# A change to a kernel

A Trainium2 kernel in Tile. Each change is traced through the code before it is run; then its result is given, and at the end why.

## The inputs

From the reference program:

~~~python
D_MODEL = 1024
BATCH = 1
SEQ = 2048
DEPTH = 1
CHUNK = 64
HEAD_DIM = 64
SGU_BLOCK = 128
A_GROUPS = 4
A_WIDTH = A_GROUPS * HEAD_DIM
B_HEADS = 6
B_WIDTH = B_HEADS * HEAD_DIM
DECAY_LORA = 64
AAA_LORA = 64
MV_LORA = 32
C_HEADS = 6
C_WIDTH = C_HEADS * HEAD_DIM
LEFT_CHUNKS = 8
BAND = (LEFT_CHUNKS + 1) * CHUNK
REL_CLIP = 256
MIX_WIDTH = A_WIDTH + B_WIDTH + C_WIDTH
A_COLS = 3 * A_WIDTH
B_SHIFT_COLS = 3 * B_WIDTH + DECAY_LORA + AAA_LORA
B_COLS = B_SHIFT_COLS + B_WIDTH
C_COLS = 4 * C_WIDTH
PROJ_COLS = A_COLS + B_COLS + C_COLS
DEEPNORM_ALPHA = (2 * DEPTH) ** 0.25
DEEPNORM_BETA = (8 * DEPTH) ** -0.25
LN_EPS = 1e-5
GN_EPS = 64e-5
kernel_name = 'hybrid_sgu_rwkv7_chunkattn_deepnorm'
_first_inputs = setup_inputs
_narrow_inputs = setup_inputs
~~~

The reference program's inputs, by name, type and shape:

~~~text
x: float32 [1, 2048, 1024]
c: float32 [1, 1024]
w_ada: float32 [1, 1024, 3072]
b_ada: float32 [1, 3072]
w_in: float32 [1, 1024, 3968]
sgu_ln_g: float32 [1, 256]
sgu_ln_b: float32 [1, 256]
w_spatial: float32 [1, 4, 128, 128]
b_spatial: float32 [1, 4, 128]
mu_shift: float32 [1, 1280]
w_decay0: float32 [1, 384]
w_decay2: float32 [1, 64, 384]
a0: float32 [1, 384]
a2: float32 [1, 64, 384]
k_k: float32 [1, 384]
k_a: float32 [1, 384]
r_k: float32 [1, 6, 64]
lnx_g: float32 [1, 384]
lnx_b: float32 [1, 384]
v0: float32 [0, 384]
v1: float32 [0, 384, 32]
v2: float32 [0, 32, 384]
rel_bias: float32 [1, 6, 513]
w_out: float32 [1, 1024, 1024]
ln_g: float32 [1, 1024]
ln_b: float32 [1, 1024]
~~~

## The kernel

This version passes the check below. Parts that the changes do not touch are left out, as marked.

~~~python
import math
from contextlib import ExitStack
import concourse.bass as bass
import concourse.tile as tile
from concourse import mybir
from concourse._compat import with_exitstack
F32 = mybir.dt.float32
F32R = mybir.dt.float32r
AF = mybir.ActivationFunctionType
ALU = mybir.AluOpType
AX = mybir.AxisListType
T = 2048
D = 1024
KT = 8
U = 512
NU = T // U
HALF = 2
C = 64
NOSYNC = mybir.DependencyInfo(mybir.DependencyClass.NoSync, mybir.DependencyReason.DATA)
NC8 = U // C
NKEY = 640
HPO = 2000
L1, L2, L3 = 1.2, 1.4, 1.6
LQ, LS, LT4, LT1 = 2.6, 1.4, 1.2, 1.0
EHALF = 0.6065306597126334 / 2
ALPHA = 2.0 ** 0.25
G_U, G_V, G_G = 0, 2, 4
G_R, G_K, G_VB, G_LO, G_GB = 6, 9, 12, 15, 16
G_Q, G_KC, G_VC, G_GC = 19, 22, 25, 28
P_C, P_BADA, P_MULO = 0, 8, 32
P_PAIR, N_PAIR = 33, 10
P_SGU = P_PAIR + 3 * N_PAIR
NPV = P_SGU + 4
K_ID, K_CENT, K_ONES, K_MASK, K_WM, K_B2, K_T0 = 0, 128, 256, 384, 512, 640, 642
NCST = 642
@with_exitstack
def kernel_body(
    ctx: ExitStack, tc: tile.TileContext,
    x: bass.AP, wada: bass.AP, win: bass.AP, wout: bass.AP, pv: bass.AP,
    cst: bass.AP, lora: bass.AP, wst: bass.AP, bsb: bass.AP, btab: bass.AP,
    lng: bass.AP, lnb: bass.AP, out: bass.AP,
):
    nc = tc.nc
    PE, V, A, G, SP = nc.tensor, nc.vector, nc.scalar, nc.gpsimd, nc.sync
    pool = ctx.enter_context(tc.tile_pool(name="sb", bufs=1))
    psum = ctx.enter_context(tc.tile_pool(name="ps", bufs=1, space=bass.MemoryType.PSUM))
    dram = ctx.enter_context(tc.tile_pool(name="dr", bufs=1, space=bass.MemoryType.DRAM))
    cnt = [0]
    def sb(shape, tag, bufs=1, dt=F32):
        cnt[0] += 1
        return pool.tile(shape, dt, tag=tag, bufs=bufs, name=f"{tag}_{cnt[0]}")
    def ps(tag, bufs, shape=(128, 512)):
        cnt[0] += 1
        return psum.tile(list(shape), F32, tag=tag, bufs=bufs, name=f"{tag}_{cnt[0]}")
    def pj():
        return ps("pj", 2)
    def at():
        return ps("at", 1)
    def rw():
        return ps("rw", 1)
    def rwp():
        return ps("rwp", 1)
    clk = [0.0]
    last_pe = [None]
    def in_order(ins, t):
        if last_pe[0] is not None:
            tc.add_manual_dep(ins, last_pe[0], NOSYNC, reason="order of the tensor engine")
        last_pe[0] = ins.name
        clk[0] += t
    def mm(o, l, r, start=True, stop=True):
        n = math.prod(r.shape[1:])
        i = PE.matmul(o, l, r, start=start, stop=stop)
        in_order(i.ins, n * (0.000417 if r.dtype == F32R else 0.00167))
    def tr(o, i, idn):
        x = PE.transpose(o, i, idn)
        in_order(x.ins, 0.00084 * i.shape[0])
    def after(t):
        return clk[0] + t
    pvt = sb([128, NPV], "pvt")
    SP.dma_start(pvt, pv)
    kc = sb([128, NCST], "kc")
    SP.dma_start(kc, cst[:, 0:NCST])
    ident = kc[:, K_ID:K_ID + 128]
    cent = kc[:, K_CENT:K_CENT + 128]
    ones_b = kc[:, K_ONES:K_ONES + 128]
# ... lines 86 to 88 left out
    thc = sb([128, 8], "thc")
    A.activation(thc, pvt[:, P_C:P_C + 8], AF.Tanh, scale=0.5)
    sc = sb([128, 8], "sc")
    V.scalar_tensor_tensor(sc, thc, 1.0, pvt[:, P_C:P_C + 8], ALU.add, ALU.mult)
    V.tensor_scalar(sc, sc, 0.5, None, ALU.mult)
    mod = sb([128, 24], "mod")
    ones1 = sb([128, 1], "ones1")
    G.memset(ones1, 1.0)
    def mod_acc(w):
        acc = sb([128, 128], "macc", bufs=2)
        V.tensor_scalar(acc, w[:, 0, :], sc[:, 0:1], None, ALU.mult)
        for k in range(1, KT):
            V.scalar_tensor_tensor(acc, w[:, k, :], sc[:, k:k + 1], acc, ALU.mult, ALU.add)
        return acc
    def mod_col(b, w, on_pe=False, acc=None):
        pm = pj()
        if on_pe:
            for k in range(KT):
                mm(pm[:, 0:1], w[:, k, :], sc[:, k:k + 1], k == 0, k == KT - 1)
        else:
            mm(pm[:, 0:1], acc or mod_acc(w), ones1)
        bias = pvt[:, P_BADA + b:P_BADA + b + 1]
        if b < 8:
            V.tensor_tensor(mod[:, b:b + 1], pm[:, 0:1], bias, ALU.add)
        else:
            V.scalar_tensor_tensor(mod[:, b:b + 1], pm[:, 0:1], 1.0, bias, ALU.add, ALU.add)
    slots = [("wl", 2), ("wl", 2), ("wh", 2), ("wh", 2), ("ns", 1), ("ar", 1), ("bk", 1), ("bt", 1),
             ("sv", 1), ("sav", 1), ("lr", 1), ("lr", 1), ("wl", 2), ("wl", 2), ("wh", 2), ("wh", 2)]
    xq0 = []
    def x_first(k0, n, tag, bufs):
        xq = sb([128, 4, 128 * n], tag, bufs=bufs)
        SP.dma_start(xq, x[0:U, k0 * 128:(k0 + n) * 128].rearrange("(i p) d -> p i d", p=128))
        for j in range(n):
            xq0.append(xq[:, :, j * 128:(j + 1) * 128])
    def h_tile(k, xk, h):
        pt = pj()
        for i in range(4):
            tr(pt[:, i * 128:(i + 1) * 128], xk[:, i, :], ident)
        hi = sb([128, U], f"hh{k}", dt=F32R)
        lo = sb([128, U], f"hl{k}", dt=F32R)
        h32 = sb([128, U], "h32", bufs=2)
        A.activation(h32, pt, AF.Identity, bias=mod[:, k:k + 1], scale=mod[:, 8 + k:9 + k])
        V.tensor_copy(hi, h32)
        V.tensor_tensor(lo, h32, hi.bitcast(F32), ALU.subtract)
        h[0].append(hi)
        h[1].append(lo)
    h0 = ([], [])
    for n in range(16):
        b = (n // 2) + 8 * (n % 2)
        tag, bufs = slots[n]
        if tag != "lr":
            w = sb([128, KT, 128], tag, bufs=bufs)
        elif n == 10:
            w2 = sb([128, 2, KT, 128], tag, bufs=bufs)
            w = w2[:, 0]
        else:
            w = w2[:, 1]
        SP.dma_start(w, wada[b])
        if n in (0, 4):
            x_first(n // 2, 2, "gb", 2)
        elif n in (7, 9, 11, 13):
            x_first((n + 1) // 2, 1, "gate" if n < 10 else "gateb", 2)
        mod_col(b, w, n % 3 == 2)
        if n % 2:
            h_tile(n // 2, xq0[n // 2], h0)
    omu = sb([128, 40], "omu")
    V.tensor_scalar(omu[:, 0:34], pvt[:, P_MULO:P_MULO + 34], -1.0, 1.0, ALU.mult, ALU.add)
    hp = sb([128, 3, 6], "hp")
    for p in range(3):
        b = P_PAIR + p * N_PAIR
        V.tensor_scalar(hp[:, p, 0:1], pvt[:, b + 3:b + 4], 0.5, None, ALU.mult)
        V.tensor_scalar(hp[:, p, 1:2], pvt[:, b + 4:b + 5], 0.5, None, ALU.mult)
        V.tensor_scalar(hp[:, p, 2:3], pvt[:, b + 5:b + 6], 0.5, None, ALU.mult)
        V.tensor_scalar(hp[:, p, 3:4], pvt[:, b + 5:b + 6], -1.0, None, ALU.mult)
        V.tensor_scalar(hp[:, p, 4:5], pvt[:, b + 6:b + 7], 0.5, None, ALU.mult)
        V.tensor_scalar(hp[:, p, 5:6], pvt[:, b + 6:b + 7], -0.5, 1.0, ALU.mult, ALU.add)
    lora_t = sb([128, 384], "lora")
    SP.dma_start(lora_t, lora)
    smask = sb([128, U], "smask")
    G.memset(smask, 1.0)
# ... lines 169 to 174 left out
    kcar = [dram.tile([128, U], F32, tag=f"kcar{p}", name=f"kcar{p}") for p in range(3)]
    vcar = [dram.tile([128, U], F32, tag=f"vcar{p}", name=f"vcar{p}") for p in range(3)]
    ydr = [[dram.tile([128, U], F32, tag=f"y{m}_{u}", name=f"y{m}_{u}") for u in range(NU)] for m in range(KT)]
    done = set()
    held = {}
    def room(tag, bufs):
        return held.get(tag, 0) < bufs
    def take(tag):
        held[tag] = held.get(tag, 0) + 1
    def free(*tags):
        for t in tags:
            held[t] -= 1
    def until(*keys):
        while not all(k in done for k in keys):
            yield None
    def next_h(u):
        h = ([], [])
        xq = []
        def step(k):
            if k % 2 == 0:
                xq[:] = [sb([128, 4, 256], "wr", bufs=2)]
                SP.dma_start(xq[0], x[u * U:(u + 1) * U, k * 128:(k + 2) * 128].rearrange("(i p) d -> p i d", p=128))
            h_tile(k, xq[0][:, :, (k % 2) * 128:(k % 2 + 1) * 128], h)
            if k == KT - 1:
                hcur[:] = [h]
        return step
    hcur = [h0]
    def split_w(src):
        wr = sb([128, KT, 128], "wr", bufs=2)
        SP.dma_start(wr, src)
        wl = sb([128, KT, 128], "wl", bufs=2, dt=F32R)
        wh = sb([128, KT, 128], "wh", bufs=2, dt=F32R)
        G.tensor_scalar(wh, wr, 1.0, 1.0, ALU.mult, ALU.mult)
        G.tensor_tensor(wl, wr, wh.bitcast(F32), ALU.subtract)
        return wh, wl
    def proj(g, evac, key, tag=None, bufs=1, then=None):
        while tag and not room(tag, bufs):
            yield None
        if tag:
            take(tag)
        hh, hl = hcur[0]
        wh, wl = split_w(win[g])
        pt = pj()
        for k in range(KT):
            mm(pt, wh[:, k, :], hh[k], k == 0, False)
            mm(pt, wh[:, k, :], hl[k], False, False)
            mm(pt, wl[:, k, :], hh[k], False, k == KT - 1)
            if then:
                then(k)
            if k < KT - 1:
                yield clk[0]
        got[key] = evac(pt)
        while accs:
            b, acc = accs.pop(0)
            mod_col(b, None, acc=acc)
        ready[key] = after(1.5)
        done.add(key)
        yield clk[0]
    got, ready = {}, {}
    def need(*keys):
        yield from until(*keys)
        yield max(ready[k] for k in keys)
    def mixer(slot, mucol, tag, bufs):
        def ev(pt):
            m = pvt[:, mucol:mucol + 1]
            o = sb([128, U], tag, bufs=bufs)
            A.activation(o, pt, AF.Copy, scale=omu[:, mucol - P_MULO:mucol - P_MULO + 1])
            V.scalar_tensor_tensor(o[:, 1:U], pt[:, 0:U - 1], m, o[:, 1:U], ALU.mult, ALU.add)
            V.scalar_tensor_tensor(o[:, 0:1], lastc[:, slot:slot + 1], m, o[:, 0:1], ALU.mult, ALU.add)
            V.tensor_copy(lastc[:, slot:slot + 1], pt[:, U - 1:U])
            return o
        return ev
    def gater(tag, bufs):
        def ev(pt):
            o = sb([128, U], tag, bufs=bufs)
            A.activation(o, pt, AF.Tanh, scale=0.5)
            V.scalar_tensor_tensor(o, o, 1.0, pt, ALU.add, ALU.mult)
            return o
        return ev
    def copier(tag, bufs, scale=1.0):
        def ev(pt):
            o = sb([128, U], tag, bufs=bufs)
            A.activation(o, pt, AF.Copy, scale=scale)
            return o
        return ev
    def spread(cols, pt, tag, bufs=1):
        big = sb([128, 4, 2, 64], tag, bufs=bufs)
        V.tensor_copy(big, cols.rearrange("p (i h) -> p i h", h=2).unsqueeze(3).to_broadcast([128, 4, 2, 64]))
        for i in range(4):
            tr(pt[:, i * 128:(i + 1) * 128], big[:, i].rearrange("p h d -> p (h d)"), ident)
        return pt
    def store_y(m, u, o):
        SP.dma_start(ydr[m][u], o)
        done.add(("y", m, u))
    HS = [slice(0, 64), slice(64, 128)]
    OS = [slice(64, 128), slice(0, 64)]
    c3 = lambda ap: ap.rearrange("p (c t) -> p c t", t=C)
    def rwkv_prep(p, u, before):
        yield after(1.5)
        yield from need(("lo", u), ("k", p, u), ("r", p, u), ("v", p, u))
        lo, k, r, v = (got[n] for n in (("lo", u), ("k", p, u), ("r", p, u), ("v", p, u)))
        b = P_PAIR + p * N_PAIR
        col = lambda i: pvt[:, b + i:b + i + 1]
# ... lines 278 to 282 left out
        A.activation(thz, pz, AF.Tanh, bias=hcol(0), scale=0.5)
# ... lines 284 to 287 left out
        A.activation(tha, pa, AF.Tanh, bias=hcol(1), scale=0.5)
        V.tensor_scalar(thz, thz, 1.0, None, ALU.add)
        ls = sb([128, U], "rc", bufs=2)
# ... lines 291 to 297 left out
        A.activation(e2, ls, AF.Exp, scale=EHALF)
        sq = sb([128, U], "rc", bufs=2)
        A.activation(sq, k, AF.Square, scale=col(5))
        yield after(3.5)
        pn = rwp()
        for i in range(4):
            mm(pn[:, 2 * i:2 * i + 2], sq[:, i * 128:(i + 1) * 128], bo2)
        rn = sb([128, 8], "rn", bufs=2)
# ... lines 306 to 308 left out
        prn = spread(rn, rwp(), "rd")
# ... lines 310 to 314 left out
        t2 = sb([128, U], "rc", bufs=2)
# ... lines 316 to 319 left out
        gb = sb([128, NC8, 2, C], "gb", bufs=2)
        for c0 in range(0, NC8, 4):
# ... lines 322 to 332 left out
        nd = dram.tile([4, NC8, 32, 32], F32, tag="nd", bufs=2, name=f"nd_{p}_{u}")
        td = dram.tile([32, 32, 32], F32, tag="td", bufs=2, name=f"td_{p}_{u}")
# ... lines 335 to 343 left out
        A.activation(kf, tha, AF.Identity, bias=hcol(5), scale=hcol(4))
# ... lines 345 to 347 left out
        rk = sb([128, U], "rc", bufs=2)
# ... lines 349 to 352 left out
        bon = sb([128, U], "bon", bufs=2)
# ... lines 354 to 360 left out
        p, u, gb, ns, ti, td = (s[n] for n in ("p", "u", "gb", "ns", "ti", "td"))
# ... lines 362 to 403 left out
    def rwkv_late(s):
        bk, ar, gb, v = s["bk"], s["ar"], s["gb"], s["v"]
        lr = sb([128, NC8, 2, 2, C], "lr")
        def lr_part(h, c0):
            A.copy(lr[HS[h], c0:c0 + 4, h], ar[HS[h], c0:c0 + 4])
        lr_part(0, 0)
        lr_part(1, 0)
        for c0 in range(0, NC8, 4):
# ... lines 412 to 424 left out
        for h in range(2):
            q = HS[h]
            yield after(1.6)
            lr_part(h, 4)
            pt = rwp()
            for c in range(NC8):
                tr(pt[:, c * C:(c + 1) * C], bk[q, c].rearrange("p s t -> p (s t)"), ident[q, q])
            if h == 0:
                A.copy(bt[:, 0].rearrange("p c t -> p (c t)"), pt)
            else:
                A.copy(bt[0:64, 1].rearrange("p c t -> p (c t)"), pt[64:128])
                A.copy(bt[64:128, 1].rearrange("p c t -> p (c t)"), pt[0:64])
        sv = sb([128, 2, NC8, C], "sv")
        sav = sb([128, 2, NC8, C], "sav")
        yield after(1.3)
        pv_ps = rwp()
        for i in range(4):
            mm(pv_ps[:, i * 128:(i + 1) * 128], v[:, i * 128:(i + 1) * 128], cent)
        pv4 = pv_ps.rearrange("p (i h d) -> p i h d", i=4, h=2)
        for h in range(2):
            o = OS[h]
            for e in range(2):
                A.copy(sv[o, h].rearrange("p (i e) d -> p i e d", e=2)[:, :, e, :], pv4[64 * e:64 * e + 64, :, h, :])
            G.tensor_copy(sav[o, h], sv[o, h])
        free("bv_in")
        s.update(lr=lr, bt=bt, sv=sv, sav=sav, late=after(1.5))
    def rwkv_chain(s):
        p, lr, bt, sv, sav, tt, pend = (s[n] for n in ("p", "lr", "bt", "sv", "sav", "tt", "pend"))
        gb = s["gb"]
        yield max(s["at"], s["late"])
        for h in range(2):
            V.tensor_copy(sv[HS[h], h, 0, :], state[p][HS[h]])
        yield after(1.0)
        py = rw()
        s["py"] = py
        for c in range(NC8):
            pr1 = ps("rc", 1)
            sp = sb([128, C], "sp", bufs=2)
            for h in range(2):
                q = HS[h]
                mm(pr1[q, 0:64], lr[:, c, h, 0, :], sv[:, h, c, :])
                A.activation(sp[q], sv[q, h, c, :], AF.Copy, scale=pend[q, c:c + 1])
            rhs = sb([128, C], "rhs", bufs=2)
            V.tensor_copy(rhs, pr1[:, 0:64])
            yield after(L1)
            for h in range(2):
                mm(pr1[HS[h], 64:128], tt[HS[h], c, :], rhs[HS[h]])
            for h in range(2):
                V.tensor_copy(sav[HS[h], h, c, :], pr1[HS[h], 64:128])
            yield after(L2)
            for h in range(2):
                mm(pr1[HS[h], 128:192], bt[:, h, c, :], sav[:, h, c, :])
            for h in range(2):
                q = HS[h]
                dst = sv[q, h, c + 1, :] if c + 1 < NC8 else state[p][q]
                V.scalar_tensor_tensor(dst, pr1[q, 128:192], pend[q, c:c + 1], sp[q], ALU.mult, ALU.add)
            for h in range(2):
                q = HS[h]
                mm(py[q, c * C:(c + 1) * C], sv[:, h, c, :], lr[:, c, h, 1, :], True, False)
                mm(py[q, c * C:(c + 1) * C], sav[q, h, c, :], gb[q, c, 1, :], False, True)
            yield after(L3)
    def rwkv_post(s):
        p, u, py, bon = (s[n] for n in ("p", "u", "py", "bon"))
        yield from need(("gb", p, u))
        gs = got["gb", p, u]
        b = P_PAIR + p * N_PAIR
        col = lambda i: pvt[:, b + i:b + i + 1]
        yg = sb([128, U], "pg")
        A.activation(yg, py, AF.Copy, scale=col(8))
        sq = sb([128, U], "pq")
        A.activation(sq, py, AF.Square)
        yield after(3.0)
        pn = rw()
        for i in range(4):
            mm(pn[:, 2 * i:2 * i + 2], sq[:, i * 128:(i + 1) * 128], bo2)
        rn = sb([128, 8], "rn2", bufs=2)
        rsq(rn, pn[:, 0:8], 1.0 / 64, 64e-5)
        yield after(5.0)
        prn = spread(rn, rw(), "pq")
        V.tensor_tensor(yg, yg, prn, ALU.mult)
        V.scalar_tensor_tensor(yg, yg, col(9), bon, ALU.add, ALU.add)
        V.scalar_tensor_tensor(gs, yg, 0.5, gs, ALU.mult, ALU.mult)
        store_y(2 + p, u, gs)
        free("gateb")
    half_m = sb([128, 8], "half_m")
    G.memset(half_m, -0.5)
    def rsq(o, src, mul, eps):
        V.tensor_scalar(o, src, mul, eps, ALU.mult, ALU.add)
        G.tensor_tensor(o, o, half_m[:, 0:o.shape[1]], ALU.pow)
    def attn_unit(p, u):
        keys = [(n, p, u) for n in ("ck", "cv", "cq", "cg")]
        bias = []
        for hh in range(2):
            bias.append(sb([128, NKEY], "bias", bufs=2))
            SP.dma_start(bias[hh], btab[2 * p + hh])
        yield from need(*keys)
        k, v, q, gs = (got[n] for n in keys)
        pt = at()
        for i in range(4):
            tr(pt[:, i * 128:(i + 1) * 128], v[:, i * 128:(i + 1) * 128], ident)
        vt = sb([128, 4, 128], "vt", bufs=3)
        A.copy(vt.rearrange("p i d -> p (i d)"), pt)
        kp = None
        if u > 0:
            kp = sb([128, U], "ck_in", bufs=3), sb([128, 4, 128], "vt", bufs=3)
            SP.dma_start(kp[0], kcar[p])
            SP.dma_start(kp[1].rearrange("p i d -> p (i d)"), vcar[p])
        if u < NU - 1:
            SP.dma_start(kcar[p], k)
            SP.dma_start(vcar[p], vt.rearrange("p i d -> p (i d)"))
        rs = sb([128, 8], "rs", bufs=2)
        def blocks(i):
            b = [(kp, j) for j in range(i, 4)] if u > 0 else []
            return b + [((k, vt), j) for j in range(0, i + 1)]
        def scores(i, h):
            bl = blocks(i)
            nb = len(bl)
            off = 128 * (5 - nb)
            qq = slice(64 * h, 64 * h + 64)
            s = ps("sc", 1, (128, NKEY))
            n = 0
            while n < nb:
                src, j = bl[n]
                m = 1
                while n + m < nb and bl[n + m][0][0] is src[0] and (n + m) < 4:
                    m += 1
                if n >= 4:
                    m = nb - n
                mm(s[:, n * 128:(n + m) * 128], q[qq, i * 128:(i + 1) * 128], src[0][qq, j * 128:(j + m) * 128])
                n += m
            pe = sb([128, NKEY], "pexp", bufs=2)
            nm = sb([128, 2], "nm", bufs=4)
            V.tensor_tensor_reduce(pe[:, 0:nb * 128], s[:, 0:nb * 128], bias[h][:, off:NKEY], -1.0, 3e38,
                                   ALU.add, ALU.min, nm[:, 0:1])
            A.activation(pe[:, 0:nb * 128], pe[:, 0:nb * 128], AF.Exp, bias=nm[:, 0:1], scale=-1.0,
                         accum_out=rs[:, 2 * i + h:2 * i + h + 1])
            return pe
        yield after(0.5)
        steps = [(i, h) for i in range(4) for h in range(2)]
        pe, t_pe = scores(0, 0), after(LQ)
        pts = []
        for n, (i, h) in enumerate(steps):
            bl = blocks(i)
            nb = len(bl)
            yield after(LS)
            if n < 7:
                nxt, t_nxt = scores(*steps[n + 1]), after(LQ)
            yield t_pe
            pT = sb([128, 5, 128], "pT", bufs=2)
            for n0 in range(0, nb, 4):
                m = min(4, nb - n0)
                if n0:
                    yield after(LT4)
                pt = at()
                for b in range(m):
                    tr(pt[:, b * 128:(b + 1) * 128], pe[:, (n0 + b) * 128:(n0 + b + 1) * 128], ident)
                dst = pT[:, n0:n0 + m, :].rearrange("p n q -> p (n q)")
                if m == 4:
                    A.copy(dst, pt[:, 0:m * 128])
                else:
                    V.tensor_copy(dst, pt[:, 0:m * 128])
            pts.append(pT)
            pe, t_pe = nxt, t_nxt
            if h == 0:
                continue
            yield after(LT1)
            po = at()
            for b in range(nb):
                src, j = bl[b]
                for hh in range(2):
                    mm(po[64 * hh:64 * hh + 64, 0:128], src[1][:, j, 64 * hh:64 * hh + 64], pts[hh][:, b, :], b == 0, b == nb - 1)
            pts = []
            gi = gs[:, i * 128:(i + 1) * 128]
            V.scalar_tensor_tensor(gi, po[:, 0:128], 0.5, gi, ALU.mult, ALU.mult)
        ri = sb([128, 8], "ri", bufs=2)
        V.reciprocal(ri, rs)
        yield after(1.5)
        pri = spread(ri, at(), "tmp", 2)
        V.tensor_tensor(gs, gs, pri, ALU.mult)
        store_y(5 + p, u, gs)
        free("ck_in", "cv_in", "cq_in", "gate")
    def sgu_unit(j, u):
        keys = [(n, j, u) for n in ("av", "au", "ag")]
        yield from need(*keys)
        v, uu_t, gs = (got[n] for n in keys)
        pt = at()
        for i in range(4):
            mm(pt[:, i * 128:(i + 1) * 128], v[:, i * 128:(i + 1) * 128], cent)
        sq = sb([128, U], "tmp", bufs=2)
        A.activation(sq, pt, AF.Square)
        rn = sb([128, 8], "rna", bufs=2)
        V.tensor_reduce(rn, sq.rearrange("p (n d) -> p n d", d=64), AX.X, ALU.add)
        rsq(rn, rn, 1.0 / 64, 1e-5)
        vn = sb([128, 4, 2, 64], "tmp", bufs=2)
        V.tensor_tensor(vn.rearrange("p i g d -> p (i g) d"), pt.rearrange("p (n d) -> p n d", d=64),
                        rn.unsqueeze(2).to_broadcast([128, 8, 64]), ALU.mult)
        yield after(7.0)
        pt = at()
        for i in range(4):
            for g in range(2):
                mm(pt[64 * g:64 * g + 64, i * 128:(i + 1) * 128], vn[:, i, g, :], wsm[:, 2 * j + g, :])
        s = sb([128, U], "tmp", bufs=2)
        V.scalar_tensor_tensor(s.rearrange("p (i t) -> p i t", i=4), pt.rearrange("p (i t) -> p i t", i=4),
                               pvt[:, P_SGU + j:P_SGU + j + 1],
                               bst[:, j, :].unsqueeze(1).to_broadcast([128, 4, 128]), ALU.mult, ALU.add)
        G.tensor_tensor(s, s, uu_t, ALU.mult)
# ... lines 631 to 649 left out
    def gate_cols(b0):
        for b in (b0, b0 + 1):
            w = sb([128, KT, 128], "wr", bufs=2)
            SP.dma_start(w, wada[b])
            acc = mod_acc(w)
            accs.append((b, acc))
# ... lines 656 to 660 left out
            def lo_ev(pt):
                lo = mixer(0, P_MULO, "lo", 2)(pt)
                A.activation(lo[0:64], lo[0:64], AF.Tanh)
                return lo
# ... lines 665 to 685 left out
    ORDER = [["B0", "C0", "B1", "C1", "A0", "B2", "C2", "A1"]] * 3 + [["B0", "C0", "B1", "C1", "B2", "A0", "C2", "A1"]]
    uorder = [(int(w[1]), u) for u in range(NU) for w in ORDER[u] if w[0] == "B"]
    def prepare():
        for n, (p, u) in enumerate(uorder):
            if n > 1:
                yield from until(("post",) + uorder[n - 2])
            yield from rwkv_prep(p, u, uorder[n - 1] if n else None)
            if n:
                yield from until(("chain",) + uorder[n - 1])
            yield from rwkv_late(unit[p, u])
            done.add(("late", p, u))
    def solves():
        for p, u in uorder:
            yield from until(("sent", p, u))
            yield from rwkv_solve(unit[p, u])
            done.add(("solved", p, u))
    def chains():
        for p, u in uorder:
            yield from until(("late", p, u), ("solved", p, u))
            yield from rwkv_chain(unit[p, u])
            done.add(("chain", p, u))
            yield from rwkv_post(unit[p, u])
            done.add(("post", p, u))
    def mixers():
        for u in range(NU):
            for w in ORDER[u]:
                if w[0] == "C":
                    yield from attn_unit(int(w[1]), u)
                elif w[0] == "A":
                    yield from sgu_unit(int(w[1]), u)
        done.add("mixed")
# ... lines 717 to 742 left out
    def split_out(n, k2, homes):
        wr = sb([128, 2, U], "wr", bufs=2)
        SP.dma_start(wr, wout[:, k2:k2 + 2, n * 512:(n + 1) * 512])
        for k in (k2, k2 + 1):
            hi, lw = homes[2 * k], homes[2 * k + 1]
            A.copy(hi, wr[:, k - k2, :])
            (V if k % 2 else G).tensor_tensor(lw, wr[:, k - k2, :], hi.bitcast(F32), ALU.subtract)
            wo[n, k] = hi, lw
    g1 = []
    def early_out():
        yield from until(("late",) + uorder[-1], ("solved",) + uorder[-1])
        g1.append(sb([128, D], "ns"))
        for n0 in range(2):
# ... lines 756 to 762 left out
        homes = []
        for tag, bufs in (("bk", 1), ("gb", 2)):
            t = sb([128, 2, U], tag, bufs=bufs, dt=F32R)
            homes += [t[:, 0], t[:, 1]]
        for tag, bufs in (("bk_in", 2), ("br_in", 2), ("bv_in", 2), ("rc", 2), ("ra", 1), ("rb", 1), ("rd", 1), ("e1", 1)):
            homes += [sb([128, U], tag, bufs=bufs, dt=F32R) for _ in range(bufs)]
        for k2 in range(0, KT, 2):
# ... lines 770 to 772 left out
    def outputs():
        yield from projections()
        homes = []
        for k in range(KT):
            homes += [sb([128, U], f"hh{k}", dt=F32R), sb([128, U], f"hl{k}", dt=F32R)]
        yield from until("wo1")
        for k2 in range(0, KT, 2):
            split_out(0, k2, homes)
        lng_t, lnb_t = [], []
        open_t = []
        def matmuls(t, order):
            u, i = t // 4, t % 4
            yield from until(*[("y", m, u) for m in range(KT)])
            yr = sb([128, KT, 128], "wr", bufs=2)
            for k in range(KT):
                SP.dma_start(yr[:, k, :], ydr[k][u][:, i * 128:(i + 1) * 128])
            yh = sb([128, KT, 128], "wh", bufs=2, dt=F32R)
            yl = sb([128, KT, 128], "wl", bufs=2, dt=F32R)
            V.tensor_copy(yh, yr)
            V.tensor_tensor(yl, yr, yh.bitcast(F32), ALU.subtract)
            if t < 2:
                xt = [sb([128, 512], "lo" if t else "h32", bufs=2) for _ in range(2)]
            else:
                xt = [sb([128, 512], tag, bufs=3) for tag in ("ck_in", "vt")]
            stt = sb([128, 2, 6], "bns", bufs=2)
            row = slice(t * 128, (t + 1) * 128)
            for n in range(2):
                SP.dma_start(xt[n], x[row, n * 512:(n + 1) * 512])
            open_t.append((row, xt, stt))
            yield clk[0]
            for n in order:
                cs = slice(n * 512, (n + 1) * 512)
                pt = pj()
                for k in range(KT):
                    woh, wol = wo[n, k]
                    mm(pt, yh[:, k, :], woh, k == 0, False)
                    mm(pt, yh[:, k, :], wol, False, False)
                    mm(pt, yl[:, k, :], woh, False, k == KT - 1)
                    yield clk[0]
                V.tensor_tensor(pt, pt, g1[0][:, cs], ALU.mult)
                V.scalar_tensor_tensor(xt[n], xt[n], ALPHA, pt, ALU.mult, ALU.add)
                V.bn_stats(stt[:, n, :], xt[n])
        def finish():
            row, xt, stt = open_t.pop(0)
            mv = sb([128, 2], "mv", bufs=2)
            V.bn_aggr(mv, stt.rearrange("p a b -> p (a b)"))
            rstd = sb([128, 2], "rstd", bufs=2)
            rsq(rstd[:, 0:1], mv[:, 1:2], 1.0, 1e-5)
            V.scalar_tensor_tensor(rstd[:, 1:2], mv[:, 0:1], -1.0, rstd[:, 0:1], ALU.mult, ALU.mult)
            for n in range(2):
                cs = slice(n * 512, (n + 1) * 512)
                A.activation(xt[n], xt[n], AF.Identity, bias=rstd[:, 1:2], scale=rstd[:, 0:1])
                V.tensor_tensor(xt[n], xt[n], lng_t[n], ALU.mult)
                G.tensor_tensor(xt[n], xt[n], lnb_t[0][:, cs], ALU.add)
                SP.dma_start(out[row, cs], xt[n])
        for t in range(T // 128):
            yield from matmuls(t, (1, 0))
            if t == 1:
                yield from until("mixed")
                lnb_t.append(sb([128, D], "ar"))
                SP.dma_start(lnb_t[0], lnb.partition_broadcast(128))
                for n in range(2):
                    lng_t.append(sb([128, 512], "cq_in", bufs=2))
                    SP.dma_start(lng_t[n], lng[n * 512:(n + 1) * 512].partition_broadcast(128))
                finish()
            if t:
                finish()
    drive([(chains(), 3 * HPO), (solves(), 2 * HPO), (prepare(), HPO), (mixers(), 0), (early_out(), 0), (outputs(), 0)])
def _layout(inp):
    import numpy as np
    f = lambda n: np.asarray(inp[n])
    x = f("x")[0]
    wada = np.ascontiguousarray(f("w_ada")[0].reshape(8, 128, 24, 128).transpose(2, 1, 0, 3))
    win = np.ascontiguousarray(f("w_in")[0].reshape(8, 128, 31, 128).transpose(2, 1, 0, 3))
    wout = np.ascontiguousarray(f("w_out")[0].reshape(8, 128, 1024).transpose(1, 0, 2))
    pv = np.zeros((128, NPV), np.float32)
    pv[:, P_C:P_C + 8] = f("c")[0].reshape(8, 128).T
    pv[:, P_BADA:P_BADA + 24] = f("b_ada")[0].reshape(24, 128).T
    mu = f("mu_shift")[0]
    pv[:, P_MULO] = mu[1152:1280]
    for p in range(3):
        s = slice(128 * p, 128 * p + 128)
        cols = [mu[0:384][s], mu[384:768][s], mu[768:1152][s]]
        cols += [f(n)[0].reshape(-1)[s] for n in ("w_decay0", "a0", "k_k", "k_a", "r_k", "lnx_g", "lnx_b")]
        for i, cc in enumerate(cols):
            pv[:, P_PAIR + p * N_PAIR + i] = cc
    for j in range(2):
        s = slice(128 * j, 128 * j + 128)
        pv[:, P_SGU + j] = f("sgu_ln_g")[0][s]
        pv[:, P_SGU + 2 + j] = f("sgu_ln_b")[0][s]
    cst = np.zeros((128, NCST + 256), np.float32)
    i = np.arange(128)
    same = (i[:, None] // 64) == (i[None, :] // 64)
    cst[:, K_ID:K_ID + 128] = np.eye(128)
    cst[:, K_CENT:K_CENT + 128] = np.eye(128) - same / 64.0
    cst[:, K_ONES:K_ONES + 128] = same
    sidx, tidx = i[:, None] % 64, np.arange(64)[None, :]
    cst[:, K_MASK:K_MASK + 64] = sidx < tidx
    cst[:, K_MASK + 64:K_MASK + 128] = sidx <= tidx
    cst[:, K_WM:K_WM + 128] = i[:, None] <= i[None, :]
    t0 = np.zeros((128, 8, 32), np.float32)
    for pp in range(128):
        for j in range(8):
            t0[pp, j, (pp // 32) * 8 + j] = 1.0
    cst[:, K_T0:K_T0 + 256] = t0.reshape(128, 256)
    cst[:64, K_B2] = 1.0
    cst[64:, K_B2 + 1] = 1.0
    lora = np.concatenate([f("w_decay2")[0], f("a2")[0]], axis=0)
    wst = np.ascontiguousarray(f("w_spatial")[0].transpose(2, 0, 1))
    bsb = np.ascontiguousarray(np.repeat(f("b_spatial")[0], 64, axis=0).reshape(2, 128, 128).transpose(1, 0, 2))
    qi, ki = np.arange(128)[:, None], np.arange(640)[None, :]
    idx = np.clip(qi + 512 - ki, -256, 256) + 256
    dead = ((qi < 64) & (ki >= 576)) | ((qi >= 64) & (ki < 64))
    btab = np.ascontiguousarray(np.where(dead[None], np.float32(-1e30), f("rel_bias")[0][:, idx]))
    return dict(x=x, wada=wada, win=win, wout=wout, pv=pv, cst=cst, lora=lora, wst=wst, bsb=bsb, btab=btab,
                lng=f("ln_g")[0], lnb=f("ln_b")[0])
_INS = ["x", "wada", "win", "wout", "pv", "cst", "lora", "wst", "bsb", "btab", "lng", "lnb"]
def kernel(**inputs):
    import numpy as _np
    import concourse.bacc as _bacc
    import concourse.tile as _tile
    from concourse.bass_utils import run_bass_kernel_spmd as _run
    nc = _bacc.Bacc("TRN2", target_bir_lowering=False, num_devices=1)
    laid = _layout(inputs)
    arrays, args = {}, []
    for name in _INS:
        a = _np.ascontiguousarray(laid[name])
        arrays[f"in_{name}_dram"] = a
        args.append(nc.dram_tensor(f"in_{name}_dram", a.shape, mybir.dt.from_np(a.dtype), kind="ExternalInput").ap())
    args.append(nc.dram_tensor("out_0_dram", (T, D), F32, kind="ExternalOutput").ap())
    with _tile.TileContext(nc, schedule_with_timeline_sim=True) as tc:
        kernel_body(tc, *args)
    r = _run(nc, [arrays], core_ids=[0])
    return r.results[0]["out_0_dram"].reshape(1, T, D)
~~~

## The check

Each version is built for the chip and then run in the instruction-level simulator with its race detector on. The run must end, and the outputs must be finite and agree with the reference within bounds. A version can fail by a data race, a semaphore race, a deadlock, NaN or inf, wrong values, a read of memory that it has not written, or a refusal by the build. The simulator fills memory that was never written with NaN and refuses most reads of bytes that still belong to an earlier tile. Tile gives a tile its slot at its first write; tiles of one tag take their slots in the order in which the code first writes them, while other ready work may be reordered; a deadlock over slots is found when the kernel is built. The race detector takes semaphore waits and drains, with what follows from them, as order. Queue order serves between TensorE's matmuls and transposes, except in the row-tile case below; on another engine it does not order a compute instruction's write after an earlier compute instruction's read, whatever the distance. It also counts as data races, when nothing orders them, two engines on one PSUM bank and 32-partition quadrant, reads included; two matmuls from different row tiles of one tiling mode into one bank and quadrant; and two Pool instructions in which different Q7 cores both read or both write the same 16 partitions, the cores being counted from each operand's start partition. A wait on an engine's compute instruction covers its earlier compute instructions. Most reads of SBUF or PSUM bytes last written under another tensor's name are refused, padding included.

## Change 1, to the kernel above

~~~diff
--- before.py
+++ after.py
@@ -19,6 +19,7 @@
 NOSYNC = mybir.DependencyInfo(mybir.DependencyClass.NoSync, mybir.DependencyReason.DATA)
 NC8 = U // C
 NKEY = 640
+SYNC = mybir.DependencyInfo(mybir.DependencyClass.Sync, mybir.DependencyReason.DATA)
 HPO = 2000
 L1, L2, L3 = 1.2, 1.4, 1.6
 LQ, LS, LT4, LT1 = 2.6, 1.4, 1.2, 1.0
@@ -36,7 +37,7 @@
 @with_exitstack
 def kernel_body(
     ctx: ExitStack, tc: tile.TileContext,
-    x: bass.AP, wada: bass.AP, win: bass.AP, wout: bass.AP, pv: bass.AP,
+    x: bass.AP, xt: bass.AP, wada: bass.AP, win: bass.AP, wout: bass.AP, pv: bass.AP,
     cst: bass.AP, lora: bass.AP, wst: bass.AP, bsb: bass.AP, btab: bass.AP,
     lng: bass.AP, lnb: bass.AP, out: bass.AP,
 ):
@@ -56,8 +57,6 @@
         return ps("pj", 2)
     def at():
         return ps("at", 1)
-    def rw():
-        return ps("rw", 1)
     def rwp():
         return ps("rwp", 1)
     clk = [0.0]
@@ -71,6 +70,7 @@
         n = math.prod(r.shape[1:])
         i = PE.matmul(o, l, r, start=start, stop=stop)
         in_order(i.ins, n * (0.000417 if r.dtype == F32R else 0.00167))
+        return i.ins
     def tr(o, i, idn):
         x = PE.transpose(o, i, idn)
         in_order(x.ins, 0.00084 * i.shape[0])
@@ -114,20 +114,12 @@
             V.scalar_tensor_tensor(mod[:, b:b + 1], pm[:, 0:1], 1.0, bias, ALU.add, ALU.add)
     slots = [("wl", 2), ("wl", 2), ("wh", 2), ("wh", 2), ("ns", 1), ("ar", 1), ("bk", 1), ("bt", 1),
              ("sv", 1), ("sav", 1), ("lr", 1), ("lr", 1), ("wl", 2), ("wl", 2), ("wh", 2), ("wh", 2)]
-    xq0 = []
-    def x_first(k0, n, tag, bufs):
-        xq = sb([128, 4, 128 * n], tag, bufs=bufs)
-        SP.dma_start(xq, x[0:U, k0 * 128:(k0 + n) * 128].rearrange("(i p) d -> p i d", p=128))
-        for j in range(n):
-            xq0.append(xq[:, :, j * 128:(j + 1) * 128])
-    def h_tile(k, xk, h):
-        pt = pj()
-        for i in range(4):
-            tr(pt[:, i * 128:(i + 1) * 128], xk[:, i, :], ident)
+    def h_tile(k, u, h):
+        h32 = sb([128, U], "h32", bufs=2)
+        SP.dma_start(h32, xt[k * 128:(k + 1) * 128, u * U:(u + 1) * U])
         hi = sb([128, U], f"hh{k}", dt=F32R)
         lo = sb([128, U], f"hl{k}", dt=F32R)
-        h32 = sb([128, U], "h32", bufs=2)
-        A.activation(h32, pt, AF.Identity, bias=mod[:, k:k + 1], scale=mod[:, 8 + k:9 + k])
+        A.activation(h32, h32, AF.Identity, bias=mod[:, k:k + 1], scale=mod[:, 8 + k:9 + k])
         V.tensor_copy(hi, h32)
         V.tensor_tensor(lo, h32, hi.bitcast(F32), ALU.subtract)
         h[0].append(hi)
@@ -144,13 +136,9 @@
         else:
             w = w2[:, 1]
         SP.dma_start(w, wada[b])
-        if n in (0, 4):
-            x_first(n // 2, 2, "gb", 2)
-        elif n in (7, 9, 11, 13):
-            x_first((n + 1) // 2, 1, "gate" if n < 10 else "gateb", 2)
         mod_col(b, w, n % 3 == 2)
         if n % 2:
-            h_tile(n // 2, xq0[n // 2], h0)
+            h_tile(n // 2, 0, h0)
     omu = sb([128, 40], "omu")
     V.tensor_scalar(omu[:, 0:34], pvt[:, P_MULO:P_MULO + 34], -1.0, 1.0, ALU.mult, ALU.add)
     hp = sb([128, 3, 6], "hp")
@@ -189,12 +177,8 @@
             yield None
     def next_h(u):
         h = ([], [])
-        xq = []
         def step(k):
-            if k % 2 == 0:
-                xq[:] = [sb([128, 4, 256], "wr", bufs=2)]
-                SP.dma_start(xq[0], x[u * U:(u + 1) * U, k * 128:(k + 2) * 128].rearrange("(i p) d -> p i d", p=128))
-            h_tile(k, xq[0][:, :, (k % 2) * 128:(k % 2 + 1) * 128], h)
+            h_tile(k, u, h)
             if k == KT - 1:
                 hcur[:] = [h]
         return step
@@ -455,10 +439,26 @@
         for h in range(2):
             V.tensor_copy(sv[HS[h], h, 0, :], state[p][HS[h]])
         yield after(1.0)
-        py = rw()
-        s["py"] = py
+        b = P_PAIR + p * N_PAIR
+        yg = sb([128, U], "pg")
+        sq = sb([128, U], "pq")
+        def outputs(c, pr1):
+            for h in range(2):
+                q = HS[h]
+                o = pr1[q, 256 + (c % 4) * C:256 + (c % 4 + 1) * C]
+                mm(o, sv[:, h, c, :], lr[:, c, h, 1, :], True, False)
+                mm(o, sav[q, h, c, :], gb[q, c, 1, :], False, True)
+            if c % 4 == 3:
+                cs = slice((c - 3) * C, (c + 1) * C)
+                A.activation(yg[:, cs], pr1[:, 256:512], AF.Copy, scale=pvt[:, b + 8:b + 9])
+                A.activation(sq[:, cs], pr1[:, 256:512], AF.Square)
         for c in range(NC8):
-            pr1 = ps("rc", 1)
+            if c:
+                outputs(c - 1, pr1)
+                if c % 4 == 0:
+                    yield after(L3)
+            if c % 4 == 0:
+                pr1 = ps("rc", 1)
             sp = sb([128, C], "sp", bufs=2)
             for h in range(2):
                 q = HS[h]
@@ -478,29 +478,23 @@
                 q = HS[h]
                 dst = sv[q, h, c + 1, :] if c + 1 < NC8 else state[p][q]
                 V.scalar_tensor_tensor(dst, pr1[q, 128:192], pend[q, c:c + 1], sp[q], ALU.mult, ALU.add)
-            for h in range(2):
-                q = HS[h]
-                mm(py[q, c * C:(c + 1) * C], sv[:, h, c, :], lr[:, c, h, 1, :], True, False)
-                mm(py[q, c * C:(c + 1) * C], sav[q, h, c, :], gb[q, c, 1, :], False, True)
             yield after(L3)
+        outputs(NC8 - 1, pr1)
+        s.update(yg=yg, sq=sq)
     def rwkv_post(s):
-        p, u, py, bon = (s[n] for n in ("p", "u", "py", "bon"))
+        p, u, yg, sq, bon = (s[n] for n in ("p", "u", "yg", "sq", "bon"))
         yield from need(("gb", p, u))
         gs = got["gb", p, u]
         b = P_PAIR + p * N_PAIR
         col = lambda i: pvt[:, b + i:b + i + 1]
-        yg = sb([128, U], "pg")
-        A.activation(yg, py, AF.Copy, scale=col(8))
-        sq = sb([128, U], "pq")
-        A.activation(sq, py, AF.Square)
         yield after(3.0)
-        pn = rw()
+        pn = rwp()
         for i in range(4):
             mm(pn[:, 2 * i:2 * i + 2], sq[:, i * 128:(i + 1) * 128], bo2)
         rn = sb([128, 8], "rn2", bufs=2)
         rsq(rn, pn[:, 0:8], 1.0 / 64, 64e-5)
         yield after(5.0)
-        prn = spread(rn, rw(), "pq")
+        prn = spread(rn, rwp(), "pq")
         V.tensor_tensor(yg, yg, prn, ALU.mult)
         V.scalar_tensor_tensor(yg, yg, col(9), bon, ALU.add, ALU.add)
         V.scalar_tensor_tensor(gs, yg, 0.5, gs, ALU.mult, ALU.mult)
@@ -536,64 +530,84 @@
         def blocks(i):
             b = [(kp, j) for j in range(i, 4)] if u > 0 else []
             return b + [((k, vt), j) for j in range(0, i + 1)]
-        def scores(i, h):
+        def scores(i):
             bl = blocks(i)
             nb = len(bl)
+            s = ps("sc", 1, (128, 1536))
+            seg = ([], [])
+            for h in range(2):
+                base = 0 if not h else 1536 - nb * 128
+                cuts = [4] if not h else [nb - 4]
+                n = 0
+                while n < nb:
+                    m = 1
+                    while n + m < nb and bl[n + m][0][0] is bl[n][0][0] and n + m not in cuts:
+                        m += 1
+                    seg[h].append((h, base + n * 128, n, m))
+                    n += m
+            a0, a1 = seg
+            if nb == 5:
+                order = [a0[0], a1[0]] + a0[1:-1] + a1[1:-1] + [a0[-1], a1[-1]]
+            else:
+                order = [z for pair in zip(a0, a1) for z in pair]
+            shared = None
+            for h, c0, n, m in order:
+                qq = slice(64 * h, 64 * h + 64)
+                src, j = bl[n]
+                ins = mm(s[:, c0:c0 + m * 128], q[qq, i * 128:(i + 1) * 128], src[0][qq, j * 128:(j + m) * 128])
+                if 512 <= c0 < 1024:
+                    if shared:
+                        tc.add_manual_dep(ins, shared, SYNC, reason="one bank, two row tiles")
+                    shared = ins.name
+            return s
+        def softmax(i, h, s):
+            nb = len(blocks(i))
             off = 128 * (5 - nb)
-            qq = slice(64 * h, 64 * h + 64)
-            s = ps("sc", 1, (128, NKEY))
-            n = 0
-            while n < nb:
-                src, j = bl[n]
-                m = 1
-                while n + m < nb and bl[n + m][0][0] is src[0] and (n + m) < 4:
-                    m += 1
-                if n >= 4:
-                    m = nb - n
-                mm(s[:, n * 128:(n + m) * 128], q[qq, i * 128:(i + 1) * 128], src[0][qq, j * 128:(j + m) * 128])
-                n += m
+            c0 = 0 if not h else 1536 - nb * 128
             pe = sb([128, NKEY], "pexp", bufs=2)
             nm = sb([128, 2], "nm", bufs=4)
-            V.tensor_tensor_reduce(pe[:, 0:nb * 128], s[:, 0:nb * 128], bias[h][:, off:NKEY], -1.0, 3e38,
+            V.tensor_tensor_reduce(pe[:, 0:nb * 128], s[:, c0:c0 + nb * 128], bias[h][:, off:NKEY], -1.0, 3e38,
                                    ALU.add, ALU.min, nm[:, 0:1])
             A.activation(pe[:, 0:nb * 128], pe[:, 0:nb * 128], AF.Exp, bias=nm[:, 0:1], scale=-1.0,
                          accum_out=rs[:, 2 * i + h:2 * i + h + 1])
             return pe
         yield after(0.5)
-        steps = [(i, h) for i in range(4) for h in range(2)]
-        pe, t_pe = scores(0, 0), after(LQ)
-        pts = []
-        for n, (i, h) in enumerate(steps):
+        s = scores(0)
+        pe = [softmax(0, h, s) for h in range(2)]
+        t_pe = after(LQ)
+        for i in range(4):
             bl = blocks(i)
             nb = len(bl)
-            yield after(LS)
-            if n < 7:
-                nxt, t_nxt = scores(*steps[n + 1]), after(LQ)
             yield t_pe
-            pT = sb([128, 5, 128], "pT", bufs=2)
-            for n0 in range(0, nb, 4):
-                m = min(4, nb - n0)
-                if n0:
+            if i < 3:
+                s = scores(i + 1)
+            pT = sb([128, 2, 5, 128], "pT")
+            nxt = []
+            for h in range(2):
+                pt = at()
+                m = min(4, nb)
+                for b in range(m):
+                    tr(pt[:, b * 128:(b + 1) * 128], pe[h][:, b * 128:(b + 1) * 128], ident)
+                A.copy(pT[:, h, 0:m, :].rearrange("p n q -> p (n q)"), pt[:, 0:m * 128])
+                if h == 0 or nb < 5:
                     yield after(LT4)
+                if h == 0 and i < 3 and nb < 5:
+                    nxt.append(softmax(i + 1, 0, s))
+            if nb == 5:
+                yield after(LT4)
                 pt = at()
-                for b in range(m):
-                    tr(pt[:, b * 128:(b + 1) * 128], pe[:, (n0 + b) * 128:(n0 + b + 1) * 128], ident)
-                dst = pT[:, n0:n0 + m, :].rearrange("p n q -> p (n q)")
-                if m == 4:
-                    A.copy(dst, pt[:, 0:m * 128])
-                else:
-                    V.tensor_copy(dst, pt[:, 0:m * 128])
-            pts.append(pT)
-            pe, t_pe = nxt, t_nxt
-            if h == 0:
-                continue
+                for h in range(2):
+                    tr(pt[:, h * 128:(h + 1) * 128], pe[h][:, 512:640], ident)
+                V.tensor_copy(pT[:, :, 4, :], pt[:, 0:256].rearrange("p (h q) -> p h q", h=2))
+            if i < 3:
+                nxt += [softmax(i + 1, h, s) for h in range(len(nxt), 2)]
+                pe, t_pe = nxt, after(LQ)
             yield after(LT1)
             po = at()
             for b in range(nb):
                 src, j = bl[b]
-                for hh in range(2):
-                    mm(po[64 * hh:64 * hh + 64, 0:128], src[1][:, j, 64 * hh:64 * hh + 64], pts[hh][:, b, :], b == 0, b == nb - 1)
-            pts = []
+                for h in range(2):
+                    mm(po[64 * h:64 * h + 64, 0:128], src[1][:, j, 64 * h:64 * h + 64], pT[:, h, b, :], b == 0, b == nb - 1)
             gi = gs[:, i * 128:(i + 1) * 128]
             V.scalar_tensor_tensor(gi, po[:, 0:128], 0.5, gi, ALU.mult, ALU.mult)
         ri = sb([128, 8], "ri", bufs=2)
@@ -791,14 +805,14 @@
             V.tensor_copy(yh, yr)
             V.tensor_tensor(yl, yr, yh.bitcast(F32), ALU.subtract)
             if t < 2:
-                xt = [sb([128, 512], "lo" if t else "h32", bufs=2) for _ in range(2)]
+                xr = [sb([128, 512], "lo" if t else "h32", bufs=2) for _ in range(2)]
             else:
-                xt = [sb([128, 512], tag, bufs=3) for tag in ("ck_in", "vt")]
+                xr = [sb([128, 512], tag, bufs=3) for tag in ("ck_in", "vt")]
             stt = sb([128, 2, 6], "bns", bufs=2)
             row = slice(t * 128, (t + 1) * 128)
             for n in range(2):
-                SP.dma_start(xt[n], x[row, n * 512:(n + 1) * 512])
-            open_t.append((row, xt, stt))
+                SP.dma_start(xr[n], x[row, n * 512:(n + 1) * 512])
+            open_t.append((row, xr, stt))
             yield clk[0]
             for n in order:
                 cs = slice(n * 512, (n + 1) * 512)
@@ -810,10 +824,10 @@
                     mm(pt, yl[:, k, :], woh, False, k == KT - 1)
                     yield clk[0]
                 V.tensor_tensor(pt, pt, g1[0][:, cs], ALU.mult)
-                V.scalar_tensor_tensor(xt[n], xt[n], ALPHA, pt, ALU.mult, ALU.add)
-                V.bn_stats(stt[:, n, :], xt[n])
+                V.scalar_tensor_tensor(xr[n], xr[n], ALPHA, pt, ALU.mult, ALU.add)
+                V.bn_stats(stt[:, n, :], xr[n])
         def finish():
-            row, xt, stt = open_t.pop(0)
+            row, xr, stt = open_t.pop(0)
             mv = sb([128, 2], "mv", bufs=2)
             V.bn_aggr(mv, stt.rearrange("p a b -> p (a b)"))
             rstd = sb([128, 2], "rstd", bufs=2)
@@ -821,10 +835,10 @@
             V.scalar_tensor_tensor(rstd[:, 1:2], mv[:, 0:1], -1.0, rstd[:, 0:1], ALU.mult, ALU.mult)
             for n in range(2):
                 cs = slice(n * 512, (n + 1) * 512)
-                A.activation(xt[n], xt[n], AF.Identity, bias=rstd[:, 1:2], scale=rstd[:, 0:1])
-                V.tensor_tensor(xt[n], xt[n], lng_t[n], ALU.mult)
-                G.tensor_tensor(xt[n], xt[n], lnb_t[0][:, cs], ALU.add)
-                SP.dma_start(out[row, cs], xt[n])
+                A.activation(xr[n], xr[n], AF.Identity, bias=rstd[:, 1:2], scale=rstd[:, 0:1])
+                V.tensor_tensor(xr[n], xr[n], lng_t[n], ALU.mult)
+                G.tensor_tensor(xr[n], xr[n], lnb_t[0][:, cs], ALU.add)
+                SP.dma_start(out[row, cs], xr[n])
         for t in range(T // 128):
             yield from matmuls(t, (1, 0))
             if t == 1:
@@ -884,9 +898,9 @@
     idx = np.clip(qi + 512 - ki, -256, 256) + 256
     dead = ((qi < 64) & (ki >= 576)) | ((qi >= 64) & (ki < 64))
     btab = np.ascontiguousarray(np.where(dead[None], np.float32(-1e30), f("rel_bias")[0][:, idx]))
-    return dict(x=x, wada=wada, win=win, wout=wout, pv=pv, cst=cst, lora=lora, wst=wst, bsb=bsb, btab=btab,
+    return dict(x=x, xt=np.ascontiguousarray(x.T), wada=wada, win=win, wout=wout, pv=pv, cst=cst, lora=lora, wst=wst, bsb=bsb, btab=btab,
                 lng=f("ln_g")[0], lnb=f("ln_b")[0])
-_INS = ["x", "wada", "win", "wout", "pv", "cst", "lora", "wst", "bsb", "btab", "lng", "lnb"]
+_INS = ["x", "xt", "wada", "win", "wout", "pv", "cst", "lora", "wst", "bsb", "btab", "lng", "lnb"]
 def kernel(**inputs):
     import numpy as _np
     import concourse.bacc as _bacc
~~~

### Trace

1. The hunks in order.
- `SYNC` is a new dependency constant. `kernel_body` gains `xt`, as do `_layout` and `_INS`.
- PSUM tag "rw" goes. `mm` returns its instruction.
- `h_tile` loads a transposed slice by DMA into `h32`. `x_first` and the "wr" loads of `next_h` go.
- `rwkv_chain`: `py` goes. Outputs land in columns 256:512 of `pr1`, one tile per four chunks, delayed by one chunk. `yg` ("pg") and `sq` ("pq") are written here.
- `rwkv_post` uses `rwp()`.
- `attn_unit`: `sc` grows to 1536 columns for both heads. `pT` becomes one [128,2,5,128] tile. Softmax is split off.
- `outputs` (the generator): `xt` is renamed `xr`.

2. PSUM space. Before: pj 2, at 1, rw 1, rwp 1, rc 1, sc 640·4 = 2560 B = 2 banks, sum 8. After: pj 2, at 1, rwp 1, rc 1, sc 6144 B = 3 banks, sum 8, which is the 8 banks of 2 KiB. In SBUF, `pT` was 2·2560 B and is 5120 B. The other tags keep their printed maxima ("gb" is 4096 B either way). No growth.

3. Arguments. `_INS` is x, xt, wada…, and the signature has the same order. `x.T` is [1024, 2048] and contiguous. The slice `xt[k*128:(k+1)*128, u*U:(u+1)*U]` is [128, 512], features on partitions, which is what the four transposes gave. Within `outputs`, every printed `xt` becomes `xr`, so nothing there picks up the DRAM input by mistake.

4. `h_tile`. The DMA writes all of `h32`. `A.activation(h32, h32, ...)` is elementwise in place, then V reads it twice. For k=0 at n=1, `mod` columns 0 and 8 come from n=0 (b=0) and n=1 (b=8). For k=7 at n=15 they are 7 and 15. Both are written before the call. Could the single `hh{k}` slot block? In `next_h`, `then(k)` comes after `mm(pt, wl[:, k, :], hh[k], ...)`, the projection's last read of that tile, so the new first write waits on work already emitted. `h32` slot k waits for V's reads of k-2, which depend only on work already emitted. No cycle.

5. Chain loop. c=0: `pr1` is allocated and columns 0:192 are used. c=1: `outputs(0, pr1)` writes 256:320. c=4: `outputs(3, pr1)` writes 448:512 of the old tile, A reads 256:512 twice, a yield follows, then a new `pr1`. c=7: `outputs(6, pr1)` writes 384:448. After the loop, `outputs(7, pr1)` writes 448:512 and A reads. Both halves of `yg` and `sq` are filled, all 128 partitions by the two heads. The new `pr1` comes after the last read of the old, so one slot suffices among the printed users.

6. Do the accumulating pairs survive the other starts in their bank? In `outputs` each head issues `True, False` and then `False, True` back to back, in quadrants 0-1 or 2-3. `in_order` keeps the PE sequence, so no other `first_mm` reaches those quadrants between the two. The Trainium skill's PSUM page says that a start clears bits, not data, so finished columns from chunks c-3..c keep their sums while later chunks start in columns 0:192. The pair is safe.

7. Row tiles in `pr1`. The K=64 operands are `tt[HS[h]]` and `sav[q, h, c]`. Head 0 is row 0 into quadrants 0-1, head 1 is row 64 into quadrants 2-3. The `lr`, `sv` and `bt` matmuls are K=128, another mode. No quadrant sees two row tiles of one mode.

8. Engines on that bank. V reads 128:192 of chunk c-1, then PE writes 256+ for c-1, then at c=4 A reads. Tile serialises different engines on one bank of a tensor, so PE waits for V and A for PE. The pair V-read, A-read is ordered through the PE write between them. At the last chunk the sequence is the same.

9. Lifetimes after the delay. `outputs(7)` precedes `done.add(("chain", p, u))`, and `prepare` waits for that key before `rwkv_late` writes new `sv`, `sav`, `lr`. `gb` and `sv` of chunk c-1 are not overwritten later: the state update writes `sv[..., c + 1, :]`. "pg" and "pq" each have one slot. `chains` runs post before the next chain, and `spread(..., "pq")` comes after the `sq` matmuls. Closed among the printed lines.

10. Post on `rwp()`: `pn` is filled by four matmuls and read by `rsq` before the yield. `prn` is read by V in the same step as `spread`. Post never holds the slot over a yield. Could prepare hold it? The printed uses in `rwkv_late` have no yield before their read. Parts of `rwkv_prep`, `rwkv_late`, `rwkv_solve`, `early_out` are left out, so neither a hold over a yield, nor another user of tags "rc" and "rw", can be judged there.

11. Score placement, u=0. nb is 1..4: head 0 at 0..nb·128 in bank 0, head 1 from 1536-nb·128 ≥ 1024 in bank 2. One segment per head, so `zip` loses none. No shared bank.

12. Score placement, u>0, nb=5. Head 0 is 0:640 cut at 4 (bank 0, then 512:640 in bank 1). Head 1 is 896:1536 cut at 1 (896:1024 in bank 1, then bank 2).
- i=0: a0 is [0,4),[4,5); a1 is [0,1),[1,4),[4,5).
- i=1: a0 is [0,3),[3,4),[4,5); a1 is [0,1),[1,3),[3,5).
- i=3: a0 is [0,1),[1,4),[4,5); a1 is [0,1),[1,5).
`order` lists each segment once in every case, and no segment crosses a bank.

13. Bank 1 takes row tile 0 (512:640) and row tile 64 (896:1024) in the same quadrants: a conflict on queue order alone. `tc.add_manual_dep(ins, shared, SYNC, ...)` makes a0[-1] depend on a1[0], with arguments the same way round as in `in_order`. A middle segment always sits between the two, so the pair does not also carry the adjacent NOSYNC edge. With a wait on completion the two are ordered. The Trainium skill asks for software synchronisation between row tiles. The next score tile's first write waits for V's reads of the old one, so tile to tile is ordered too.

14. V on the shared bank: the head 0 read of 0:640 waits for a0[-1], which follows a1[0]. Later a1 segments write only bank 2. Head 1's read starts at `1536 - nb * 128`, matching `base`. No collision, no unwritten column.

15. Softmax slots. "pexp" has two. For nb<5, `softmax(i + 1, 0, s)` is emitted after the head 0 transposes, the last reads of the old pe[0]. Head 1 follows after its own. For nb=5 both come after the transposes of 512:640. `pT` is rewritten only after the previous i's `po` matmuls. Its index `pT[:, h, b, :]` runs over written b: 0..3 by A.copy, 4 by V for nb=5. At i=3 no softmax is emitted. `at()` is emptied before every yield. Closes.

16. Weighing. Every printed buffer is written before it is read, each slot is reused only after emitted reads, and the sums are unchanged. The riskiest new access is the two row tiles in bank 1 of `sc`, closed by the SYNC edge. Remaining doubt lies in its lowering and in unseen users of "rwp", "rc", "rw". The forecast is a pass.

Verdict before the run: it passes the check (chance of passing: 77 in 100).

### Result

The version failed with a data race.

~~~text
PsumBankConflict: PSUM bank conflict (core 0): PE WRITE(sc_694_3841) and the earlier PE WRITE(sc_694_3841) both use PSUM bank 5, partitions 0-31, and nothing orders them: the earlier instruction is PE instruction #1798 and engine PE is only synchronized with PE instructions through #1768. PSUM collision: two Tensor Engine matmuls from different row tiles (stationary operands at SBUF partitions 64 and 0, tiling mode 64x128) write the same PSUM bank quadrant (partitions 0-127 and 0-127) without ordering. The PE array runs different row tiles of one tiling mode concurrently; on trn2 this is NRT error 1004 (PSUM_COLLISION) at 4 or more fp32 columns per matmul and silently wrong sums at 1-2 columns.
Prior Instruction I-3843 :  PE Matmult out=[dt.float32@sc_694_3841_set+896:[[1536, 128], [1, 128]]] in=[dt.float32@ck_in_691_3829_set+32768:[[512, 64], [1, 128]], dt.float32@cq_in_671_3696_set+32768:[[512, 64], [1, 128]]] start_tensor_calc=True stop_tensor_calc=True tile_size=(64, 128) tile_position=(64, 0) 
Current Instruction I-3845 :  PE Matmult out=[dt.float32@sc_694_3841_set+512:[[1536, 128], [1, 128]]] in=[dt.float32@ck_in_642_3522_set:[[512, 64], [1, 128]], dt.float32@cq_in_671_3696_set:[[512, 64], [1, 128]]] start_tensor_calc=True stop_tensor_calc=True tile_size=(64, 128) tile_position=(0, 0) 
~~~

## Trying a fix

Two matmuls of `scores(0)` at a later `u` write bank 5 of PSUM, the middle bank of `sc`. I-3843 is `a1[0]`: row tile 64, columns 896:1024. I-3845 is `a0[-1]`: row tile 0, columns 512:640. I-3844, by the printed order, is `a1[1]`. The added `tc.add_manual_dep(ins, shared, SYNC, ...)` names this pair, yet PE is synchronized only through #1768 and the earlier matmul is #1798, so the edge gave no wait. Placing both heads in one bank set the fault off. A repair can supply a completion wait between the two. A VectorE access to that bank between them does: it waits for `a1[0]`, and `a0[-1]` waits for it. This keeps the three-bank layout. For `nb` below 5 the heads use separate banks, and no other printed place has the slip.

~~~diff
--- before.py
+++ after.py
@@ -20,5 +20,4 @@
 NC8 = U // C
 NKEY = 640
-SYNC = mybir.DependencyInfo(mybir.DependencyClass.Sync, mybir.DependencyReason.DATA)
 HPO = 2000
 L1, L2, L3 = 1.2, 1.4, 1.6
@@ -551,13 +550,10 @@
             else:
                 order = [z for pair in zip(a0, a1) for z in pair]
-            shared = None
             for h, c0, n, m in order:
                 qq = slice(64 * h, 64 * h + 64)
                 src, j = bl[n]
-                ins = mm(s[:, c0:c0 + m * 128], q[qq, i * 128:(i + 1) * 128], src[0][qq, j * 128:(j + m) * 128])
-                if 512 <= c0 < 1024:
-                    if shared:
-                        tc.add_manual_dep(ins, shared, SYNC, reason="one bank, two row tiles")
-                    shared = ins.name
+                mm(s[:, c0:c0 + m * 128], q[qq, i * 128:(i + 1) * 128], src[0][qq, j * 128:(j + m) * 128])
+                if h and c0 < 1024:
+                    V.tensor_copy(s[:, c0:c0 + 1], s[:, c0:c0 + 1])
             return s
         def softmax(i, h, s):
~~~

For `nb == 5`, VectorE copies column 896 onto itself after `a1[0]`. Tile serialises two engines on one bank, so PE waits for that copy before `a0[-1]`, and the copy itself waited for `a1[0]`. All 128 partitions are covered and the value is unchanged. No tile or byte is added, and the dependencies form no cycle. The remaining risk is a later fault that this one hid, in the shared `rwp` slot or in left-out lines. Chance of passing: 83 in 100.

The patched version passed the check.

The run confirms the cause. The patch cures the fault: head 0's last segment now waits for a VectorE copy that itself waits for `a1[0]`, though the version was not run on a chip. It adds one copy per five-block score tile. The three-bank layout and the rest of the change stay, and the printed lines show no other place to mend.

## Why change 1 failed

The deciding rule, stated in the check and in the message, is that PE queue order does not serve between two matmuls from different row tiles of one tiling mode into one bank and quadrant. Before the change each `sc` tile held one head, and the next tile's first write waited for V's read of the old one in the single slot. The Trainium skill's PSUM page leaves this synchronisation to software and gives error 1004 from 4 fp32 columns; these write 128. The hazard is real on a chip.

The trace in hindsight. Step 13 went wrong. It found the right two matmuls and the conflict, then closed it with "With a wait on completion the two are ordered". Nothing printed showed such a wait. The code showed that `mm` returns a PE instruction and that `shared` names another one, so the edge ran from PE to PE, where the check grants queue order and excepts row tiles. The middle segment that step 13 counted is there in every case, but gives no order either.

Step 16 repeats the error: "closed by the SYNC edge". Step 14's read of head 0 does not help, since it comes after both matmuls. The patched version puts a V access between them instead. The segment lists in step 12 and the bank sum of 8 in step 2 recount correctly. The trace named no second fault, and the run showed none.

To carry over. When matmuls from different row tiles of one tiling mode write one PSUM bank and 32-partition quadrant, look for a semaphore wait that lies between them, for instance through a V read of the first for which the second waits. A manual dependency with TensorE at both ends yielded none here.
